# A change to a kernel

A Trainium2 kernel in Tile for eight cores. Each change is traced through the code before it is run; then its result is given, and at the end why.

## The inputs

From the reference program:

~~~python
D_MODEL = 1024
BATCH = 1
SEQ = 1024
DEPTH = 2
N_A_LAYERS = DEPTH // 2
N_B_LAYERS = DEPTH - N_A_LAYERS
INNER_A = 2 * D_MODEL
HEADS_A = 4
HEAD_DIM_A = INNER_A // HEADS_A
QKV_BLOCK = 4
CONV_K = 4
CHUNK = 64
HEAD_DIM_B = 128
HEADS_B = D_MODEL // HEAD_DIM_B
INNER_B = HEADS_B * HEAD_DIM_B
GROUPS_B = ((128, 1), (512, 4), (2048, 16))
N_GROUPS_B = len(GROUPS_B)
BLOCK_B = 128
ALPHA = (2 * DEPTH) ** 0.25
BETA = (8 * DEPTH) ** -0.25
LN_EPS = 1e-5
kernel_name = 'yoco_mlstm_dilated_swa_deepnorm'
_drawn_inputs = setup_float32
def setup_float32(seed: int = 0) -> dict:
    key = jax.random.key(0)
    ks = jax.random.split(key, 20)
    nrm = jax.random.normal
    f32 = jnp.float32
    x = nrm(ks[0], (BATCH, SEQ, D_MODEL), f32)
    ln_g = 1.0 + 0.02 * nrm(ks[1], (DEPTH, D_MODEL), f32)
    ln_b = 0.02 * nrm(ks[2], (DEPTH, D_MODEL), f32)
    a_w_in = nrm(ks[3], (N_A_LAYERS, D_MODEL, 3 * INNER_A), f32) * D_MODEL ** -0.5
    a_conv_w = nrm(ks[4], (N_A_LAYERS, CONV_K, INNER_A), f32) * CONV_K ** -0.5
    a_conv_b = 0.02 * nrm(ks[5], (N_A_LAYERS, INNER_A), f32)
    nblk = INNER_A // QKV_BLOCK
    a_wq = nrm(ks[6], (N_A_LAYERS, nblk, QKV_BLOCK, QKV_BLOCK), f32) * QKV_BLOCK ** -0.5
    a_wk = nrm(ks[7], (N_A_LAYERS, nblk, QKV_BLOCK, QKV_BLOCK), f32) * QKV_BLOCK ** -0.5
    a_wv = nrm(ks[8], (N_A_LAYERS, nblk, QKV_BLOCK, QKV_BLOCK), f32) * QKV_BLOCK ** -0.5
    a_w_if = nrm(ks[9], (N_A_LAYERS, 3 * INNER_A, 2 * HEADS_A), f32) * (3 * INNER_A) ** -0.5
    a_b_if = jnp.concatenate([0.1 * nrm(ks[10], (N_A_LAYERS, HEADS_A), f32),
                              jnp.linspace(3.0, 6.0, HEADS_A, dtype=f32)[None]
                              + 0.1 * nrm(ks[11], (N_A_LAYERS, HEADS_A), f32)], axis=-1)
    a_gn_g = 1.0 + 0.02 * nrm(ks[12], (N_A_LAYERS, INNER_A), f32)
    a_skip = 1.0 + 0.02 * nrm(ks[13], (N_A_LAYERS, INNER_A), f32)
    a_w_out = nrm(ks[14], (N_A_LAYERS, INNER_A, D_MODEL), f32) * INNER_A ** -0.5 * BETA
    b_w_kv = nrm(ks[15], (D_MODEL, 2 * N_GROUPS_B * INNER_B), f32) * D_MODEL ** -0.5
    b_w_in = nrm(ks[16], (N_B_LAYERS, D_MODEL, (N_GROUPS_B + 1) * INNER_B), f32) * D_MODEL ** -0.5
    b_w_out = nrm(ks[17], (N_B_LAYERS, INNER_B, D_MODEL), f32) * INNER_B ** -0.5 * BETA
    return {'x': x, 'ln_g': ln_g, 'ln_b': ln_b, 'a_w_in': a_w_in, 'a_conv_w': a_conv_w, 'a_conv_b': a_conv_b,
            'a_wq': a_wq, 'a_wk': a_wk, 'a_wv': a_wv, 'a_w_if': a_w_if, 'a_b_if': a_b_if, 'a_gn_g': a_gn_g,
            'a_skip': a_skip, 'a_w_out': a_w_out, 'b_w_kv': b_w_kv, 'b_w_in': b_w_in, 'b_w_out': b_w_out}
def setup_float32(seed=0):
    import zlib
    import numpy as np
    out = dict(_drawn_inputs(seed))
    spreads = {}
    factors = {'a_conv_b': 7.979, 'a_gn_g': 8.0, 'a_skip': 8.0}
    for name, (base, spread) in spreads.items():
        noise = np.random.default_rng([zlib.crc32(name.encode()), seed]).standard_normal(out[name].shape)
        drawn = base * np.exp(spread * noise) if base else spread * noise
        out[name] = __import__('jax').numpy.asarray(drawn.astype(out[name].dtype))
    for name, factor in factors.items():
        out[name] = (out[name] * factor).astype(out[name].dtype)
    return out
def setup_inputs():
    return {k: jnp.asarray(v).astype(jnp.bfloat16) for k, v in setup_float32(0).items()}
~~~

## The kernel

This version passes the check below.

~~~python
from contextlib import ExitStack
import numpy as np
import ml_dtypes
from concourse import mybir
import concourse.bass as bass
from concourse.replica_groups import get_hbm_peer
F32 = mybir.dt.float32
BF = mybir.dt.bfloat16
ACT = mybir.ActivationFunctionType
OP = mybir.AluOpType
AX = mybir.AxisListType
ENG = mybir.EngineType
GROUPS = [list(range(8))]
ALPHA = float((2 * 2) ** 0.25)
LN_EPS = 1e-5
NEG = -1e30
DIL = (1, 4, 16)
LNEXP = "natural_log_exp_and_others"
SILU = "silu_and_others"
def input_shard_spec():
    return {}
def _bias_table():
    t = np.zeros((8, 128, 3, 256), np.float32)
    p = np.arange(128)[:, None]
    c = np.arange(256)[None, :]
    for h in range(8):
        slope = 2.0 ** -(h + 1)
        for g, dil in enumerate(DIL):
            if g < 2:
                j = p + 128 - c
                ok = (j >= 0) & (j <= 128)
            else:
                j = 32 + p // 4 - c // 4
                ok = (j >= 0) & (p % 4 == c % 4)
            t[h, :, g] = np.where(ok, -slope * (j * dil), NEG)
    return t.astype(ml_dtypes.bfloat16)
def _perm_tables():
    p = np.arange(128)[:, None]
    q = np.arange(128)[None, :]
    fwd = np.zeros((128, 4, 128), np.float32)
    for c in range(4):
        fwd[:, c] = (q % 4 == c) & (q // 4 == p % 32)
    bwd = fwd.transpose(2, 1, 0).copy()
    tmask = np.zeros((128, 4, 4), np.float32)
    tmask[np.arange(128), :, np.arange(128) // 32] = 1.0
    return np.concatenate([fwd.reshape(128, -1), bwd.reshape(128, -1), tmask.reshape(128, -1)], 1).astype(ml_dtypes.bfloat16)
def _const_table():
    ident = np.eye(128, dtype=np.float32)
    bd = np.zeros((128, 32, 4), np.float32)
    bd[np.arange(128), np.arange(128) // 4] = 1.0
    return np.concatenate([ident, bd.reshape(128, 128)], 1).astype(ml_dtypes.bfloat16)
def _core_table():
    t = np.zeros((8, 128, 265), np.float32)
    row = np.arange(128) % 8
    for c in range(8):
        h = c // 2
        t[c, :, 0:128] = (row == h)[:, None]
        t[c, :, 128:256] = (row == 4 + h)[:, None]
        t[c, :, 256 + (c // 2) * 2:256 + (c // 2) * 2 + 2] = 0.5
        t[c, 8:16, 264] = -1.0
    return t.astype(ml_dtypes.bfloat16)
def kernel(tc, ins, outs):
    nc = tc.nc
    pid = nc.partition_id()
    own = pid * 256
    hb = pid * 128
    x_d = ins["x"][0]
    w_in = ins["a_w_in"][0].rearrange("(k p) (g c) -> p k g c", p=128, g=3)
    bias_tab = nc.inline_tensor(_bias_table(), name="bias_tab")
    perm_tab = nc.inline_tensor(_perm_tables(), name="perm_tab")
    const_tab = nc.inline_tensor(_const_table(), name="const_tab")
    core_tab = nc.inline_tensor(_core_table(), name="core_tab")
    with (
        tc.sbuf_pool(name="per", bufs=1) as per,
        tc.sbuf_pool(name="wk", bufs=2) as wk,
        tc.psum_pool(name="pmm", bufs=4) as pmm,
        tc.psum_pool(name="pac", bufs=2) as pac,
        tc.psum_pool(name="psm", bufs=2) as psm,
        tc.manual_schedule(engines={ENG.PE, ENG.Activation, ENG.SP}),
        ExitStack() as stack,
    ):
        def T(shape, dt, name, tag=None):
            return per.tile(shape, dt, name=name, tag=tag or name)
        early_cm = tc.sbuf_pool(name="early", bufs=1)
        early = early_cm.__enter__()
        def E(shape, dt, name):
            return early.tile(shape, dt, name=name)
        xT = T([128, 2, 8, 512], BF, "xT")
        w_own = E([128, 8, 256], BF, "w_own")
        w_zo = T([128, 8, 2, 256], BF, "w_zo")
        const = T([128, 256], BF, "const")
        core = T([128, 265], BF, "core")
        prow = E([6, 256], BF, "prow")
        lrow = E([32, 128], BF, "lrow")
        wqk = E([128, 2, 3, 4], BF, "wqk")
        wif = E([128, 3, 2, 8], BF, "wif")
        bif = T([16, 1], BF, "bif")
        gng = T([128, 256], BF, "gng")
        wifv = ins["a_w_if"][0].rearrange("(s r) g -> s r g", s=3)
        for i in range(2):
            nc.scalar.dma_start(out=w_own[:, 4 * i:4 * i + 4, :], in_=w_in[:, 4 * i:4 * i + 4, 0, bass.ds(own, 256)])
        nc.gpsimd.dma_start(out=const[:], in_=const_tab[:, :])
        nc.gpsimd.dma_start(out=prow[0:4, :], in_=ins["a_conv_w"][0][:, bass.ds(own, 256)])
        for i, nm in enumerate(("a_conv_b", "a_skip")):
            nc.gpsimd.dma_start(out=prow[4 + i:5 + i, :], in_=ins[nm][0:1, bass.ds(own, 256)])
        for tb in range(2):
            for k in range(8):
                q = nc.scalar if k % 2 else nc.sync
                q.dma_start_transpose(out=xT[:, tb, k, :], in_=x_d[tb * 512:tb * 512 + 512, k * 128:(k + 1) * 128])
        for i, nm in enumerate(("a_wq", "a_wk", "a_wv")):
            nc.gpsimd.dma_start(out=wqk[:, :, i, :], in_=ins[nm][0].rearrange("n i j -> (n i) j")[bass.ds(own, 256), :].rearrange("(c p) j -> p c j", p=128))
        for s in range(3):
            nc.gpsimd.dma_start(out=wif[:, s], in_=wifv[s, bass.ds(own, 256), :].rearrange("(c p) g -> p c g", p=128))
        nc.gpsimd.dma_start(out=core[:], in_=core_tab[bass.ds(pid, 1), :, :].rearrange("o p a -> (o p) a"))
        for d in range(2):
            nc.gpsimd.dma_start(out=bif[8 * d:8 * d + 8, :], in_=ins["a_b_if"][0].rearrange("(g o) -> g o", o=1))
        nc.sync.dma_start(out=w_zo[:, :, 0, :], in_=w_in[:, :, 1, bass.ds(own, 256)])
        nc.sync.dma_start(out=w_zo[:, :, 1, :], in_=w_in[:, :, 2, bass.ds(own, 256)])
        for i, nm in enumerate(("ln_g", "ln_b")):
            nc.sync.dma_start(out=lrow[16 * i:16 * i + 16, :], in_=ins[nm].rearrange("l (c p) -> (l c) p", p=128))
        nc.sync.dma_start(out=gng[:], in_=ins["a_gn_g"][0][bass.ds(own, 256)].partition_broadcast(128))
        xTo = T([128, 2, 8, 64], BF, "xTo")
        for H in range(2):
            nc.sync.dma_start(out=xTo[:, H], in_=xT[:, H, :, bass.ds(pid * 64, 64)])
        wout = [T([128, 16, 1024], BF, "woutA", "wout"), None]
        wB = T([128, 8, 10, 128], BF, "wB")
        bias = T([128, 3, 256], BF, "bias")
        perm = T([128, 1040], BF, "perm")
        queued = []
        def bulk(out, in_):
            d = nc.sync.dma_start(out=out, in_=in_)
            if len(queued) >= 2:
                tc.add_manual_dep(d.ins, queued[-2].ins.name,
                                  mybir.DependencyInfo(mybir.DependencyClass.Sync, mybir.DependencyReason.DATA),
                                  reason="bulk load in flight")
            queued.append(d)
        ident = const[:, 0:128]
        bdm = const[:, 128:256]
        gsel = core[:, 0:256].rearrange("p (a b) -> p a b", a=2)
        pmk = T([128, 8], F32, "pmk")
        nm16 = T([16, 1], F32, "nm16")
        nc.scalar.preload_act_table_set(SILU)
        onesm = T([128, 128], BF, "onesm")
        nc.vector.memset(onesm[:], 1.0)
        onesd = T([128, 128], BF, "onesd")
        nc.vector.memset(onesd[:], 1.0 / 1024)
        zeros = T([128, 512], BF, "zeros")
        nc.vector.memset(zeros[:], 0.0)
        one1 = T([1, 1], F32, "one1")
        nc.vector.memset(one1[:], 1.0)
        epsb = T([128, 1], F32, "epsb")
        nc.vector.memset(epsb[:], LN_EPS)
        xm = E([128, 2, 1032], BF, "xm")
        nc.vector.memset(xm[:, :, 0:8], 0.0)
        xc = E([128, 2, 1024], BF, "xc")
        prm = T([128, 2, 6], F32, "prm")
        lnf = T([128, 2, 2, 8], F32, "lnf")
        pp6 = psm.tile([128, 2, 6], BF, tag="sm", name="pp6")
        for c in range(2):
            nc.tensor.transpose(pp6[:, c, :], prow[:, c * 128:c * 128 + 128], ident[0:6, 0:6])
        nc.vector.tensor_copy(prm[:], pp6[:])
        pxs = [pmm.tile([128, 512], F32, tag="mm", name="pxm%d" % c) for c in range(4)]
        def xm_mm(tb, k):
            for c in range(2):
                nc.tensor.matmul(pxs[2 * tb + c][:], lhsT=w_own[:, k, c * 128:c * 128 + 128],
                                 rhs=xT[:, tb, k, :], start=(k == 0), stop=(k == 7))
        def xm_copy(tb):
            nc.scalar.copy(xm[:, 0, 8 + tb * 512:520 + tb * 512], pxs[2 * tb][:])
            nc.vector.tensor_copy(xm[:, 1, 8 + tb * 512:520 + tb * 512], pxs[2 * tb + 1][:])
        dg = E([128, 2, 4, 128], BF, "dg")
        for c in range(2):
            for kk in range(4):
                nc.vector.tensor_scalar(dg[:, c, kk, :], ident, prm[:, c, kk:kk + 1], None, OP.mult)
        def conv_pe(c, tb):
            a = pac.tile([128, 512], F32, tag="ac", name="cvp")
            for kk in range(4):
                o = 5 + kk + tb * 512
                nc.tensor.matmul(a[:], lhsT=dg[:, c, kk, :], rhs=xm[:, c, o:o + 512], start=(kk == 0), stop=(kk == 3))
            nc.scalar.activation(xc[:, c, tb * 512:(tb + 1) * 512], a[:], ACT.Silu, bias=prm[:, c, 4:5])
        def conv(c, tb):
            a = early.tile([128, 512], F32, tag="cva", name="cva", bufs=2)
            o = 8 + tb * 512
            nc.vector.tensor_scalar(a[:], xm[:, c, o:o + 512], prm[:, c, 3:4], None, OP.mult)
            for kk in range(3):
                s = o - 3 + kk
                nc.vector.scalar_tensor_tensor(a[:], xm[:, c, s:s + 512], prm[:, c, kk:kk + 1], a[:], OP.mult, OP.add)
            return a
        def conv_act(c, tb, a):
            nc.scalar.activation(xc[:, c, tb * 512:(tb + 1) * 512], a[:], ACT.Silu, bias=prm[:, c, 4:5])
        MT = E([128, 2, 3, 128], BF, "MT")
        for c in range(2):
            nc.vector.tensor_tensor(
                MT[:, c].rearrange("p s (n j) -> p s n j", j=4),
                bdm.rearrange("p (o n j) -> p o n j", o=1, j=4).broadcast_to([128, 3, 32, 4]),
                wqk[:, c].rearrange("p s (o j) -> p s o j", o=1).broadcast_to([128, 3, 32, 4]), OP.mult)
        wif16 = E([128, 3, 2, 2, 8], BF, "wif16")
        nc.vector.tensor_copy(wif16[:].rearrange("p s c d g -> p (s c) d g"),
                              wif[:].rearrange("p s c (o g) -> p (s c) o g", o=1).broadcast_to([128, 6, 2, 8]))
        nc.vector.tensor_copy(nm16[:], core[0:16, 264:265])
        nc.vector.tensor_copy(pmk[:], core[:, 256:264])
        bif8 = T([16, 1], F32, "bif8")
        nc.vector.tensor_scalar(bif8[:], bif[:], 0.125, None, OP.mult)
        skd = T([128, 2, 128], BF, "skd")
        for c in range(2):
            nc.vector.tensor_scalar(skd[:, c, :], ident, prm[:, c, 5:6], None, OP.mult)
        for k in range(8):
            xm_mm(0, k)
        xm_copy(0)
        for k in range(4):
            xm_mm(1, k)
        M = E([128, 2, 3, 128], BF, "M")
        for c in range(2):
            pt = psm.tile([128, 3, 128], BF, tag="sm", name="ptM")
            for s in range(3):
                nc.tensor.transpose(pt[:, s, :], MT[:, c, s, :], ident)
            nc.vector.tensor_copy(M[:, c], pt[:])
        for c in range(2):
            conv_pe(c, 0)
        weff = T([128, 2, 2, 16], BF, "weff")
        pw = psm.tile([128, 2, 2, 16], F32, tag="sm", name="pw")
        w16 = lambda s, c: wif16[:, s, c].rearrange("p d g -> p (d g)")
        for c in range(2):
            nc.tensor.matmul(pw[:, c, 0, :], lhsT=MT[:, c, 0, :], rhs=w16(0, c), start=True, stop=False)
            nc.tensor.matmul(pw[:, c, 0, :], lhsT=MT[:, c, 1, :], rhs=w16(1, c), start=False, stop=True)
            nc.tensor.matmul(pw[:, c, 1, :], lhsT=MT[:, c, 2, :], rhs=w16(2, c), start=True, stop=True)
        nc.vector.tensor_copy(weff[:], pw[:])
        for k in range(4, 8):
            xm_mm(1, k)
        th = T([128, 8, 256], BF, "th")
        gz = T([128, 8, 256], BF, "gz")
        sxz = T([128, 8, 256], BF, "sxz")
        def zo_mm(tb):
            pz = pmm.tile([128, 512], F32, tag="mm", name="pz")
            for k in range(8):
                nc.tensor.matmul(pz[:], lhsT=xT[:, tb // 4, k, (tb % 4) * 128:(tb % 4) * 128 + 128],
                                 rhs=w_zo[:, k].rearrange("p a b -> p (a b)"), start=(k == 0), stop=(k == 7))
            return pz
        def zo_act(tb, pz):
            zs = wk.tile([128, 256], BF, tag="zs", name="zs", bufs=4)
            nc.scalar.activation(zs[:], pz[:, 0:256], ACT.Silu)
            nc.scalar.activation(th[:, tb, :], pz[:, 256:512], ACT.Tanh, scale=0.5)
            nc.gpsimd.tensor_tensor(gz[:, tb, :], zs[:], gng[:], OP.mult)
            return zs
        def zo_skip(tb, zs):
            nc.vector.tensor_tensor(sxz[:, tb, :], sxz[:, tb, :], zs[:], OP.mult)
        gsend = E([16, 1024], BF, "gsend")
        gall = [E([128, 512], BF, "gall%d" % H) for H in range(2)]
        qk = T([128, 2, 2, 4, 512], BF, "qk", "qk")
        def gates(tb):
            ts = slice(tb * 512, tb * 512 + 512)
            pg = psm.tile([16, 512], F32, tag="sm", name="pg")
            for c in range(2):
                nc.tensor.matmul(pg[:], lhsT=weff[:, c, 0, :], rhs=xc[:, c, ts], start=(c == 0), stop=False)
                nc.tensor.matmul(pg[:], lhsT=weff[:, c, 1, :], rhs=xm[:, c, 8 + tb * 512:520 + tb * 512], start=False, stop=(c == 1))
            gf = early.tile([16, 512], F32, tag="gf", name="gf")
            nc.vector.tensor_scalar(gf[:], pg[:], bif8[:], None, OP.add)
            gh = early.tile([16, 512], BF, tag="gh", name="gh")
            nc.vector.tensor_copy(gh[:], gf[:])
            nc.vector.scalar_tensor_tensor(gsend[:, ts], gh[:], nm16[:], gf[:], OP.mult, OP.add)
            for c in range(2):
                pq = pmm.tile([128, 512], F32, tag="mm", name="pq")
                nc.tensor.matmul(pq[:], lhsT=M[:, c, 0, :], rhs=xc[:, c, ts], start=True, stop=True)
                nc.scalar.copy(qk[:, tb, 0, c, :], pq[:])
                pk = pmm.tile([128, 512], F32, tag="mm", name="pk")
                nc.tensor.matmul(pk[:], lhsT=M[:, c, 1, :], rhs=xc[:, c, ts], start=True, stop=True)
                nc.scalar.mul(qk[:, tb, 0, 2 + c, :], pk[:], 512.0 ** -0.5)
            with tc.collective(replica_groups=GROUPS, shared_outs=[gall[tb][:], qk[:, tb, 1]], sems=2) as cc:
                r0, r1 = cc.sems
                cc.remote_dma_broadcast_einops(gall[tb][:], gsend[:, ts], remote_sem=r0, repeat="R p f -> S (R p) f")
                cc.wait_inc(r0, 16, acquire=[gall[tb][:]])
                for arm in tc.SwitchCoreId([ENG.Pool], n=128):
                    peer = get_hbm_peer(arm.pa)
                    cc.remote_dma(qk[:, tb, 1], qk[:, tb, 0], remote_sem=r1, pid=peer.peer_pid, routing_id=peer.peer_routing_id,
                                  dma_engine_mask=peer.peer_dma_mask)
                cc.wait_inc(r1, 16, acquire=[qk[:, tb, 1]])
        V = T([128, 8, 264], BF, "V")
        nc.gpsimd.memset(V[:, :, 256:264], 1.0)
        def vskip(tb):
            pv = pmm.tile([128, 512], F32, tag="mm", name="pv")
            for c in range(2):
                nc.tensor.matmul(pv[:, c * 128:c * 128 + 128], lhsT=xm[:, c, 8 + tb * 128:136 + tb * 128], rhs=M[:, c, 2, :], start=True, stop=True)
            for c in range(2):
                nc.tensor.matmul(pv[:, 256 + c * 128:384 + c * 128], lhsT=xc[:, c, tb * 128:tb * 128 + 128], rhs=skd[:, c, :], start=True, stop=True)
            nc.scalar.copy(V[:, tb, 0:256], pv[:, 0:256])
            nc.vector.tensor_copy(sxz[:, tb, :], pv[:, 256:512])
        FM = T([128, 2, 1024], F32, "FM", "FM")
        Fr, Mr = FM[:, 0], FM[:, 1]
        Gcol = T([128, 8], F32, "Gcol")
        enm = T([128, 8], F32, "enm")
        def gaterows(H):
            ts = slice(H * 512, H * 512 + 512)
            pf = pmm.tile([128, 512], F32, tag="mm", name="pf")
            nc.tensor.matmul(pf[:], lhsT=gsel[:, 1, :], rhs=gall[H][:], start=True, stop=True)
            pi = pmm.tile([128, 512], F32, tag="mm", name="pi")
            nc.tensor.matmul(pi[:], lhsT=gsel[:, 0, :], rhs=gall[H][:], start=True, stop=True)
            a = early.tile([128, 512], F32, tag="ga", name="ga", bufs=2)
            nc.scalar.activation(a[:], pf[:], ACT.Abs)
            mf = early.tile([128, 512], F32, tag="gm", name="gm", bufs=2)
            nc.vector.tensor_scalar(mf[:], pf[:], 0.0, None, OP.min)
            nc.scalar.activation(a[:], a[:], ACT.Exp, scale=-1.0)
            nc.scalar.activation(a[:], a[:], ACT.Ln, bias=1.0)
            nc.vector.tensor_tensor_scan(Fr[:, ts], mf[:], a[:], 0.0 if H == 0 else Fr[:, 511:512], OP.add, OP.subtract)
            G = early.tile([128, 512], F32, tag="gg", name="gg", bufs=2)
            nc.vector.tensor_tensor(G[:], pi[:], Fr[:, ts], OP.subtract)
            nc.vector.tensor_tensor_scan(Mr[:, ts], G[:], G[:], 0.0 if H == 0 else Mr[:, 511:512], OP.max, OP.max)
            return G
        def gatecols(H, G):
            pc = psm.tile([128, 8], F32, tag="sm", name="pc")
            for b in range(4):
                nc.tensor.matmul(pc[:, b:b + 1], lhsT=G[0:1, b * 128:b * 128 + 128], rhs=one1[:], start=True, stop=True)
            for b in range(4):
                o = H * 512 + b * 128
                nc.tensor.matmul(pc[:, 4 + b:5 + b], lhsT=Fr[0:1, o:o + 128], rhs=one1[:], start=True, stop=False)
                nc.tensor.matmul(pc[:, 4 + b:5 + b], lhsT=Mr[0:1, o:o + 128], rhs=one1[:], start=False, stop=True)
            nc.vector.tensor_copy(Gcol[:, 4 * H:4 * H + 4], pc[:, 0:4])
            nc.scalar.activation(enm[:, 4 * H:4 * H + 4], pc[:, 4:8], ACT.Exp, scale=-1.0)
        gates(0)
        xm_copy(1)
        cv = [conv(c, 1) for c in range(2)]
        pz0 = zo_mm(0)
        zs = [zo_act(0, pz0)]
        pz1 = zo_mm(1)
        conv_act(0, 1, cv[0])
        zs.append(zo_act(1, pz1))
        conv_act(1, 1, cv[1])
        gates(1)
        nc.scalar.preload_act_table_set(LNEXP)
        G0 = gaterows(0)
        for tb in range(2):
            vskip(tb)
        pz2 = zo_mm(2)
        pz3 = zo_mm(3)
        nc.scalar.preload_act_table_set(SILU)
        zs.append(zo_act(2, pz2))
        zs.append(zo_act(3, pz3))
        for tb in range(2, 4):
            vskip(tb)
        for tb in range(4):
            zo_skip(tb, zs[tb])
        nc.scalar.preload_act_table_set(LNEXP)
        gatecols(0, G0)
        wA = ins["a_w_out"][0].rearrange("(k p) c -> p k c", p=128)
        for i in range(8):
            bulk(wout[0][:, 2 * i:2 * i + 2, :], wA[:, 2 * i:2 * i + 2, :])
        bin_ = ins["b_w_in"][0].rearrange("(k p) (g c) -> p k g c", p=128, g=4)
        bkv = ins["b_w_kv"].rearrange("(k p) (g c) -> p k g c", p=128, g=6)
        srcs = []
        for g in range(3):
            srcs += [(g, bin_[:, :, g, bass.ds(hb, 128)]), (3 + g, bkv[:, :, 2 * g, bass.ds(hb, 128)])]
        srcs += [(9, bin_[:, :, 3, bass.ds(hb, 128)])]
        srcs += [(6 + g, bkv[:, :, 2 * g + 1, bass.ds(hb, 128)]) for g in range(3)]
        for wi, src in srcs[:7]:
            bulk(wB[:, :, wi, :], src)
        bulk(bias[:], bias_tab[bass.ds(pid, 1), :, :, :].rearrange("o p a b -> (o p) a b"))
        bulk(perm[:], perm_tab[:, :])
        for wi, src in srcs[7:]:
            bulk(wB[:, :, wi, :], src)
        SCt = T([128, 12, 512], BF, "SCt", "SC")
        SC = [SCt[:, 0:4], SCt[:, 4:12]]
        uu = [T([128, 4, 256], F32, "uu%d" % H) for H in range(2)]
        def scores(H):
            for sb in range(4 * H + 4):
                t0 = max(sb - 4 * H, 0) * 128
                w = 512 - t0
                tt = slice(H * 512 + t0, H * 512 + 512)
                Wt = wk.tile([128, 512], F32, tag="Wt", name="Wt", bufs=3)
                if sb >= 4 * H:
                    nc.vector.tensor_scalar(Wt[:, :w], Mr[:, tt], Gcol[:, sb:sb + 1], 0.0, OP.subtract, OP.max)
                    nc.scalar.activation(Wt[:, :w], Wt[:, :w], ACT.Exp, scale=-1.0)
                    nc.gpsimd.affine_select(out=Wt[:, :128], in_=Wt[:, :128], pattern=[[1, 128]], compare_op=OP.is_ge,
                                            fill=0.0, base=0, channel_multiplier=-1)
                else:
                    nc.scalar.activation(Wt[:, :w], Mr[:, tt], ACT.Exp, scale=-1.0, bias=Gcol[:, sb:sb + 1])
                psc = pmm.tile([128, 512], F32, tag="mm", name="psc")
                for i, (who, c) in enumerate(((0, 0), (0, 1), (1, 0), (1, 1))):
                    nc.tensor.matmul(psc[:, :w], lhsT=qk[:, sb // 4, who, 2 + c, (sb % 4) * 128:(sb % 4) * 128 + 128],
                                     rhs=qk[:, H, who, c, t0:512], start=(i == 0), stop=(i == 3))
                nc.vector.tensor_tensor(SC[H][:, sb, t0:512], psc[:, :w], Wt[:, :w], OP.mult)
        mvs = [None, None]
        def pv_b(H, b):
            if b == 0:
                mvs[H] = (wk.tile([128, 4, 2], F32, tag="mv", name="mv"), wk.tile([128, 4, 1], F32, tag="den", name="den"))
            mv, den = mvs[H]
            tb = 4 * H + b
            pn = pac.tile([128, 264], F32, tag="ac", name="pn")
            for sb in range(tb + 1):
                nc.tensor.matmul(pn[:, 0:257], lhsT=SC[H][:, sb, b * 128:b * 128 + 128], rhs=V[:, sb, 0:257],
                                 start=(sb == 0), stop=(sb == tb))
            nc.vector.scalar_tensor_tensor(uu[H][:, b, :], th[:, tb, :], 1.0, pn[:, 0:256], OP.add, OP.mult)
            nc.vector.tensor_copy(den[:, b, :], pn[:, 256:257])
            bs = wk.tile([128, 6], F32, tag="bs", name="bs")
            nc.vector.bn_stats(bs[:], uu[H][:, b, :])
            nc.vector.bn_aggr(mv[:, b, :], bs[:])
        def pv_send(H):
            mv, den = mvs[H]
            r2 = wk.tile([128, 4, 1], F32, tag="r2", name="r2")
            nc.vector.scalar_tensor_tensor(den[:], den[:], -1.0, den[:], OP.mult, OP.max)
            nc.vector.tensor_tensor(den[:, :, 0], den[:, :, 0], enm[:, 4 * H:4 * H + 4], OP.max)
            nc.vector.reciprocal(r2[:], den[:])
            nc.vector.tensor_scalar(r2[:], r2[:], 0.5, None, OP.mult)
            sq = wk.tile([128, 4, 1], F32, tag="sq", name="sq")
            snd = T([128, 4, 2], F32, "snd%d" % H)
            nc.vector.tensor_tensor(sq[:], mv[:, :, 0:1], mv[:, :, 0:1], OP.mult)
            nc.vector.tensor_tensor(sq[:], sq[:], mv[:, :, 1:2], OP.add)
            nc.vector.tensor_tensor(sq[:], sq[:], r2[:], OP.mult)
            nc.vector.tensor_tensor(snd[:, :, 1:2], sq[:], r2[:], OP.mult)
            nc.vector.tensor_tensor(snd[:, :, 0:1], mv[:, :, 0:1], r2[:], OP.mult)
            sall = T([128, 8, 8], F32, "sall%d" % H)
            with tc.collective(replica_groups=GROUPS, shared_outs=[sall[:]], sems=1) as cc:
                (recv,) = cc.sems
                cc.remote_dma_broadcast_einops(sall[:], snd[:].rearrange("p a b -> p (a b)"), remote_sem=recv, repeat="R p f -> S p R f")
                cc.wait_inc(recv, 16, acquire=[sall[:]])
            return r2, sall
        def gnorm(H, r2, sall):
            sm = wk.tile([128, 8, 8], F32, tag="sms", name="sms")
            nc.vector.tensor_tensor(sm[:], sall[:], pmk[:].rearrange("p (r o) -> p r o", o=1).broadcast_to([128, 8, 8]), OP.mult)
            ss = wk.tile([128, 4, 2], F32, tag="ss", name="ss")
            nc.vector.tensor_reduce(ss[:].rearrange("p a b -> p (a b)"), sm[:].rearrange("p r x -> p x r"), AX.X, OP.add)
            va = wk.tile([128, 4, 1], F32, tag="va", name="va")
            nc.vector.tensor_tensor(va[:], ss[:, :, 0:1], ss[:, :, 0:1], OP.mult)
            nc.vector.tensor_tensor(va[:], ss[:, :, 1:2], va[:], OP.subtract)
            nc.vector.tensor_scalar(va[:], va[:], 0.0, None, OP.max)
            nc.scalar.activation(va[:], va[:], ACT.Ln, bias=epsb[:])
            nc.scalar.activation(va[:], va[:], ACT.Exp, scale=-0.5)
            ac = wk.tile([128, 4, 2], F32, tag="acf", name="acf")
            nc.vector.tensor_tensor(ac[:, :, 0:1], va[:], r2[:], OP.mult)
            nc.vector.tensor_tensor(ac[:, :, 1:2], ss[:, :, 0:1], va[:], OP.mult)
            nc.vector.tensor_scalar(ac[:, :, 1:2], ac[:, :, 1:2], -1.0, None, OP.mult)
            yT = L([128, 2, 512], BF, "yT%d" % H)
            pt = psm.tile([128, 2, 4, 128], BF, tag="sm", name="pty")
            for b in range(4):
                tb = 4 * H + b
                hn = late.tile([128, 256], BF, tag="hn", name="hn", bufs=4)
                nc.scalar.activation(hn[:], uu[H][:, b, :], ACT.Identity, scale=ac[:, b, 0:1], bias=ac[:, b, 1:2])
                nc.vector.tensor_tensor(hn[:], hn[:], gz[:, tb, :], OP.mult)
                nc.vector.tensor_tensor(hn[:], hn[:], sxz[:, tb, :], OP.add)
                for c in range(2):
                    nc.tensor.transpose(pt[:, c, b, :], hn[:, c * 128:c * 128 + 128], ident)
            nc.scalar.copy(yT[:, 0], pt[:, 0].rearrange("p b t -> p (b t)"))
            nc.vector.tensor_copy(yT[:, 1], pt[:, 1].rearrange("p b t -> p (b t)"))
            ya = L([128, 8, 2, 64], BF, "ya%d" % H)
            with tc.collective(replica_groups=GROUPS, shared_outs=[ya[:]], sems=1) as cc:
                (recv,) = cc.sems
                cc.remote_dma_broadcast_einops(ya[:], yT[:], remote_sem=recv, rearrange="R p k (S f) -> S p R k f")
                cc.wait_inc(recv, 16, acquire=[ya[:]])
            return ya
        def op_mm(layer, yall, nct, res):
            po = pac.tile([128, 8, 64], F32, tag="ac", name="po")
            for oc in range(8):
                for k in range(nct):
                    nc.tensor.matmul(po[:, oc, :], lhsT=wout[layer][:, k, oc * 128:oc * 128 + 128], rhs=yall(k),
                                     start=(k == 0), stop=(k == nct - 1))
            r = late.tile([128, 8, 64], F32, tag="lr", name="lr", bufs=2)
            nc.vector.scalar_tensor_tensor(r[:], res, ALPHA, po[:], OP.mult, OP.add)
            rb = late.tile([128, 2, 8, 64], BF, tag="lrb", name="lrb", bufs=2)
            nc.vector.tensor_copy(rb[:, 0], r[:])
            nc.scalar.activation(rb[:, 1], r[:], ACT.Square)
            return r, rb
        def op_ln(r, rb):
            ps = psm.tile([128, 2, 64], F32, tag="sm", name="ps")
            for i in range(2):
                for oc in range(8):
                    nc.tensor.matmul(ps[:, i, :], lhsT=onesd[:], rhs=rb[:, i, oc, :], start=(oc == 0), stop=(oc == 7))
            st = late.tile([128, 4, 64], F32, tag="lst", name="lst", bufs=2)
            nc.vector.tensor_copy(st[:, 0:2], ps[:])
            nc.vector.tensor_tensor(st[:, 2], st[:, 0], st[:, 0], OP.mult)
            nc.vector.tensor_tensor(st[:, 2], st[:, 1], st[:, 2], OP.subtract)
            nc.vector.tensor_scalar(st[:, 2], st[:, 2], 0.0, None, OP.max)
            nc.scalar.activation(st[:, 3], st[:, 2], ACT.Ln, bias=epsb[:])
            nc.scalar.activation(st[:, 3], st[:, 3], ACT.Exp, scale=-0.5)
            nc.vector.tensor_tensor(r[:], r[:], st[:, 0:1, :].broadcast_to([128, 8, 64]), OP.subtract)
            nc.vector.tensor_tensor(r[:], r[:], st[:, 3:4, :].broadcast_to([128, 8, 64]), OP.mult)
            return r
        def affine(dst, r, layer):
            bc = lambda i: lnf[:, i, layer, :].rearrange("p (c o) -> p c o", o=1).broadcast_to([128, 8, 64])
            nc.vector.tensor_tensor(r[:], r[:], bc(0), OP.mult)
            nc.vector.tensor_tensor(dst, r[:], bc(1), OP.add)
        def x1_send(H, r):
            x1b = x1own[H]
            affine(x1b[:], r, 0)
            with tc.collective(replica_groups=GROUPS, shared_outs=[x1T[:, H]], sems=1) as cc:
                (recv,) = cc.sems
                cc.remote_dma_broadcast_einops(x1T[:, H], x1b[:], remote_sem=recv, repeat="R p k f -> S p k (R f)")
                cc.wait_inc(recv, 16, acquire=[x1T[:, H]])
        x1own = [T([128, 8, 64], BF, "x1own%d" % H) for H in range(2)]
        scores(0)
        G1 = gaterows(1)
        for tb in range(4, 8):
            vskip(tb)
        ptl = psm.tile([128, 32], BF, tag="sm", name="ptl")
        nc.tensor.transpose(ptl[:], lrow[:], ident[0:32, 0:32])
        nc.vector.tensor_copy(lnf[:], ptl[:].rearrange("p (a b c) -> p a b c", a=2, b=2))
        gatecols(1, G1)
        early_cm.__exit__(None, None, None)
        late = stack.enter_context(tc.sbuf_pool(name="late", bufs=1, reuse_waits="tile"))
        def L(shape, dt, name, tag=None):
            return late.tile(shape, dt, name=name, tag=tag or name)
        for b in range(4):
            pv_b(0, b)
        g0 = pv_send(0)
        scores(1)
        pz4 = zo_mm(4)
        ya0 = gnorm(0, *g0)
        nc.scalar.preload_act_table_set(SILU)
        zo_skip(4, zo_act(4, pz4))
        for tb in range(5, 8):
            zo_skip(tb, zo_act(tb, zo_mm(tb)))
        nc.scalar.preload_act_table_set(LNEXP)
        x1T = T([128, 2, 8, 512], BF, "x1T", "xT")
        r0 = op_mm(0, lambda k: ya0[:, k // 2, k % 2, :], 16, xTo[:, 0])
        pv_b(1, 0)
        pv_b(1, 1)
        x1_send(0, op_ln(*r0))
        pv_b(1, 2)
        pv_b(1, 3)
        g1 = pv_send(1)
        qk4 = T([128, 4, 1024], BF, "qk4", "w_zo")
        qk2 = L([128, 2, 1024], BF, "qk2")
        qB = [qk4[:, 0], qk4[:, 1], qk2[:, 0]]
        kB = [qk4[:, 2], qk4[:, 3], qk2[:, 1]]
        vB = [L([128, 2, 4, 128], BF, "vB%d" % g) for g in range(3)]
        zB = L([128, 1024], BF, "zB")
        def qcols(t, g, H, i):
            if g == 0:
                return t[:, H * 512 + i * 128:H * 512 + i * 128 + 128]
            return t[:, H * 512:H * 512 + 512].rearrange("p (u r) -> p r u", r=4)[:, i, :]
        def kcols(t, g, H, i):
            if g == 0:
                s = H * 512 + i * 128
                return t[:, max(s - 128, 0):s + 128], (256 if s else 128)
            return t[:, 0:(H + 1) * 512].rearrange("p (u r) -> p r u", r=4)[:, i, :], 128 * (H + 1)
        fwd = lambda c: perm[:, c * 128:c * 128 + 128]
        bwd = lambda c: perm[:, 512 + c * 128:512 + c * 128 + 128]
        tmask = perm[:, 1024:1040].rearrange("p (c t) -> p c t", c=4)
        outr = outs[0][0].rearrange("(h r p) f -> h p r f", h=2, p=64)
        def proj_qk(H, gs):
            hs = slice(H * 512, H * 512 + 512)
            for g in gs:
                for dst, wi, sc in ((qB[g], g, 128.0 ** -0.5), (kB[g], 3 + g, 1.0)):
                    pp = pmm.tile([128, 512], F32, tag="mm", name="pp")
                    for k in range(8):
                        nc.tensor.matmul(pp[:], lhsT=wB[:, k, wi, :], rhs=x1T[:, H, k, :], start=(k == 0), stop=(k == 7))
                    if wi < 3:
                        nc.scalar.mul(dst[:, hs], pp[:], sc)
                    else:
                        nc.vector.tensor_copy(dst[:, hs], pp[:])
        def scoresB(H):
            Ssb = T([128, 3, 4, 256], F32, "Ssb", "SC")
            mx = wk.tile([128, 3, 4], BF, tag="mx", name="mx")
            for g in range(3):
                for i in range(4):
                    kap, n = kcols(kB[g], g, H, i)
                    ps = pmm.tile([128, 256], F32, tag="mm", name="psB")
                    nc.tensor.matmul(ps[:, :n], lhsT=ident, rhs=bias[:, g, 256 - n:256], start=True, stop=False)
                    nc.tensor.matmul(ps[:, :n], lhsT=qcols(qB[g], g, H, i), rhs=kap, start=False, stop=True)
                    nc.vector.tensor_scalar(Ssb[:, g, i, :n], ps[:, :n], 0.0, -3e38, OP.add, OP.max, accum_out=mx[:, g, i:i + 1])
            m12 = wk.tile([128, 4], BF, tag="m12", name="m12")
            nc.vector.tensor_tensor(m12[:], mx[:, 1, :], mx[:, 2, :], OP.max)
            am = wk.tile([128, 4, 4], BF, tag="am", name="am")
            nc.vector.tensor_tensor(am[:], tmask, m12[:].rearrange("p (c o) -> p c o", o=1).broadcast_to([128, 4, 4]), OP.mult)
            return Ssb, mx, am
        def max1(mx, am):
            pb = psm.tile([128, 4], F32, tag="sm", name="pb")
            for c in range(4):
                nc.tensor.matmul(pb[:], lhsT=fwd(c), rhs=am[:, c, :], start=(c == 0), stop=(c == 3))
            M0 = wk.tile([128, 4], BF, tag="M0", name="M0")
            nc.vector.tensor_tensor(M0[:], mx[:, 0, :], pb[:], OP.max)
            nM = wk.tile([128, 2, 4], F32, tag="nM", name="nM")
            nc.vector.tensor_scalar(nM[:, 0, :], M0[:], -1.0, None, OP.mult)
            return M0, nM
        def max2(M0, nM):
            pb2 = psm.tile([128, 4, 4], F32, tag="sm", name="pb2")
            for c in range(4):
                nc.tensor.matmul(pb2[:, c, :], lhsT=bwd(c), rhs=M0[:], start=True, stop=True)
            t2 = wk.tile([128, 4, 4], F32, tag="t2", name="t2")
            nc.vector.tensor_tensor(t2[:], pb2[:], tmask, OP.mult)
            nc.vector.tensor_reduce(nM[:, 1, :], t2[:], AX.X, OP.add, negate=True)
        def proj_z(H):
            hs = slice(H * 512, H * 512 + 512)
            pp = pmm.tile([128, 512], F32, tag="mm", name="pzB")
            for k in range(8):
                nc.tensor.matmul(pp[:], lhsT=wB[:, k, 9, :], rhs=x1T[:, H, k, :], start=(k == 0), stop=(k == 7))
            nc.vector.tensor_scalar(zB[:, hs], pp[:], -60.0, None, OP.max)
            ez = late.tile([128, 512], F32, tag="ez", name="ez", bufs=2)
            nc.scalar.activation(ez[:], zB[:, hs], ACT.Exp, scale=-1.0)
            return ez
        def proj_v0(H):
            X = x1T[:, H]
            pp = pmm.tile([128, 4, 128], F32, tag="mm", name="pvB")
            for i in range(4):
                for k in range(8):
                    nc.tensor.matmul(pp[:, i, :], lhsT=X[:, k, i * 128:i * 128 + 128], rhs=wB[:, k, 6, :], start=(k == 0), stop=(k == 7))
            nc.vector.tensor_copy(vB[0][:, H], pp[:])
        def proj_v12(H, i2):
            X = x1T[:, H]
            pp = pmm.tile([128, 2, 256], F32, tag="mm", name="pvB2")
            for i in range(2):
                for k in range(8):
                    nc.tensor.matmul(pp[:, i, :], lhsT=qcols(X[:, k, :], 1, 0, 2 * i2 + i), rhs=wB[:, k, 7:9, :].rearrange("p a b -> p (a b)"), start=(k == 0), stop=(k == 7))
            nc.vector.tensor_copy(vB[1][:, H, 2 * i2:2 * i2 + 2], pp[:, :, 0:128])
            nc.scalar.copy(vB[2][:, H, 2 * i2:2 * i2 + 2], pp[:, :, 128:256])
        def exps(H, Ssb, nM):
            P = T([128, 3, 4, 256], BF, "P%d" % H, "FM")
            for g in range(3):
                for i in range(4):
                    _, n = kcols(kB[g], g, H, i)
                    nc.scalar.activation(P[:, g, i, :n], Ssb[:, g, i, :n], ACT.Exp, bias=nM[:, min(g, 1), i:i + 1])
            return P
        def pv(H, P):
            PT = late.tile([128, 3, 4, 2, 128], BF, tag="PT", name="PT")
            for g in range(3):
                pt = psm.tile([128, 4, 2, 128], BF, tag="sm", name="ptP")
                for i in range(4):
                    _, n = kcols(kB[g], g, H, i)
                    for j in range(n // 128):
                        nc.tensor.transpose(pt[:, i, 2 - n // 128 + j, :], P[:, g, i, j * 128:j * 128 + 128], ident)
                lo = 0 if H else 1
                if g == 0 and not H:
                    nc.vector.tensor_copy(PT[:, g, 0, 1, :], pt[:, 0, 1, :])
                    nc.vector.tensor_copy(PT[:, g, 1:4], pt[:, 1:4])
                else:
                    nc.vector.tensor_copy(PT[:, g, :, lo:2, :], pt[:, :, lo:2, :])
            dn = pac.tile([128, 512], F32, tag="ac", name="dn")
            oT = pac.tile([128, 512], F32, tag="ac", name="oT")
            for which, acc in ((0, dn), (1, oT)):
                nc.tensor.matmul(acc[:], lhsT=onesm[:], rhs=zeros[:], start=True, stop=False)
                for g in range(3):
                    for i in range(4):
                        _, n = kcols(kB[g], g, H, i)
                        for j in range(2 - n // 128, 2):
                            if g == 0:
                                kt = H * 4 + i - 1 + j
                                v = vB[0][:, kt // 4, kt % 4, :]
                            else:
                                v = vB[g][:, H - 1 + j, i, :]
                            nc.tensor.matmul(qcols(acc, g, 0, i), lhsT=(v if which else onesm[:]), rhs=PT[:, g, i, j, :],
                                             start=False, stop=(g == 2 and i == 3 and j == 1))
            return dn, oT
        def yout(H, dn, oT, ez):
            hs = slice(H * 512, H * 512 + 512)
            rd = late.tile([128, 512], F32, tag="rd", name="rd", bufs=1)
            nc.vector.scalar_tensor_tensor(rd[:], ez[:], 1.0, dn[:], OP.add, OP.mult)
            nc.scalar.activation(rd[:], rd[:], ACT.Ln)
            nc.scalar.activation(rd[:], rd[:], ACT.Exp, scale=-1.0)
            nc.vector.tensor_tensor(rd[:], rd[:], zB[:, hs], OP.mult)
            yB = L([128, 512], BF, "yB%d" % H, "ya%d" % H)
            nc.vector.tensor_tensor(yB[:], oT[:], rd[:], OP.mult)
            yb = L([128, 8, 64], BF, "yb%d" % H)
            with tc.collective(replica_groups=GROUPS, shared_outs=[yb[:]], sems=1) as cc:
                (recv,) = cc.sems
                cc.remote_dma_broadcast_einops(yb[:], yB[:], remote_sem=recv, rearrange="R p (S f) -> S p R f")
                cc.wait_inc(recv, 16, acquire=[yb[:]])
            return yb
        def final(H, r):
            x2b = L([128, 8, 64], BF, "x2b%d" % H)
            affine(x2b[:], r, 1)
            pt = psm.tile([64, 8, 128], BF, tag="sm", name="pto")
            for oc in range(8):
                nc.tensor.transpose(pt[:, oc, :], x2b[:, oc, :], ident)
            fin = L([64, 1024], BF, "fin%d" % H, "yT%d" % H)
            nc.scalar.copy(fin[:], pt[:].rearrange("p a b -> p (a b)"))
            fall = T([64, 8, 1024], BF, "fall%d" % H, "qk")
            with tc.collective(replica_groups=GROUPS, shared_outs=[fall[:]], sems=1) as cc:
                (recv,) = cc.sems
                cc.remote_dma_broadcast_einops(fall[:], fin[:], remote_sem=recv, repeat="R p f -> S p R f")
                cc.wait_inc(recv, 16, acquire=[fall[:]])
            nc.sync.dma_start(out=outr[H], in_=fall[:])
        proj_qk(0, (0, 1))
        ya1 = gnorm(1, *g1)
        proj_qk(0, (2,))
        r1 = op_mm(0, lambda k: ya1[:, k // 2, k % 2, :], 16, xTo[:, 1])
        wout[1] = T([128, 16, 1024], BF, "woutB", "wout")
        wBo = ins["b_w_out"][0].rearrange("(k p) c -> p k c", p=128)
        for i in range(4):
            bulk(wout[1][:, 2 * i:2 * i + 2, :], wBo[:, 2 * i:2 * i + 2, :])
        ez0 = proj_z(0)
        x1_send(1, op_ln(*r1))
        S0, mx0, am0 = scoresB(0)
        proj_v0(0)
        M00, nM0 = max1(mx0, am0)
        proj_v12(0, 0)
        max2(M00, nM0)
        proj_v12(0, 1)
        P0 = exps(0, S0, nM0)
        proj_qk(1, (0, 1, 2))
        dn0, oT0 = pv(0, P0)
        yb0 = yout(0, dn0, oT0, ez0)
        S1, mx1, am1 = scoresB(1)
        ez1 = proj_z(1)
        M01, nM1 = max1(mx1, am1)
        r0 = op_mm(1, lambda k: yb0[:, k, :], 8, x1own[0][:])
        max2(M01, nM1)
        P1 = exps(1, S1, nM1)
        proj_v0(1)
        proj_v12(1, 0)
        proj_v12(1, 1)
        dn1, oT1 = pv(1, P1)
        yb1 = yout(1, dn1, oT1, ez1)
        final(0, op_ln(*r0))
        final(1, op_ln(*op_mm(1, lambda k: yb1[:, k, :], 8, x1own[1][:])))
~~~

## The check

Each version is built for the chip and then run in the instruction-level simulator with its race detector on. The run must end, and the outputs must be finite and agree with the reference within bounds. A version can fail by a data race, a semaphore race, a deadlock, NaN or inf, wrong values, a read of memory that it has not written, or a refusal by the build. The simulator fills memory that was never written with NaN and refuses most reads of bytes that still belong to an earlier tile. Tile gives a tile its slot at its first write; tiles of one tag take their slots in the order in which the code first writes them, while other ready work may be reordered; a deadlock over slots is found when the kernel is built.

## Change 1, to the kernel above

~~~diff
--- before.py
+++ after.py
@@ -97,32 +97,30 @@
         bif = T([16, 1], BF, "bif")
         gng = T([128, 256], BF, "gng")
         wifv = ins["a_w_if"][0].rearrange("(s r) g -> s r g", s=3)
-        for i in range(2):
-            nc.scalar.dma_start(out=w_own[:, 4 * i:4 * i + 4, :], in_=w_in[:, 4 * i:4 * i + 4, 0, bass.ds(own, 256)])
+        xn = T([128, 8, 1024], BF, "xn", "wout")
+        xv = x_d.rearrange("(a p) d -> p a d", p=128)
+        for i in range(4):
+            nc.sync.dma_start(out=xn[:, 2 * i:2 * i + 2, :], in_=xv[:, 2 * i:2 * i + 2, :])
+            if i == 1:
+                nc.scalar.dma_start(out=w_own[:], in_=w_in[:, :, 0, bass.ds(own, 256)])
+        nc.scalar.dma_start(out=w_zo[:, :, 0, :], in_=w_in[:, :, 1, bass.ds(own, 256)])
+        nc.scalar.dma_start(out=w_zo[:, :, 1, :], in_=w_in[:, :, 2, bass.ds(own, 256)])
         nc.gpsimd.dma_start(out=const[:], in_=const_tab[:, :])
         nc.gpsimd.dma_start(out=prow[0:4, :], in_=ins["a_conv_w"][0][:, bass.ds(own, 256)])
         for i, nm in enumerate(("a_conv_b", "a_skip")):
             nc.gpsimd.dma_start(out=prow[4 + i:5 + i, :], in_=ins[nm][0:1, bass.ds(own, 256)])
-        for tb in range(2):
-            for k in range(8):
-                q = nc.scalar if k % 2 else nc.sync
-                q.dma_start_transpose(out=xT[:, tb, k, :], in_=x_d[tb * 512:tb * 512 + 512, k * 128:(k + 1) * 128])
         for i, nm in enumerate(("a_wq", "a_wk", "a_wv")):
             nc.gpsimd.dma_start(out=wqk[:, :, i, :], in_=ins[nm][0].rearrange("n i j -> (n i) j")[bass.ds(own, 256), :].rearrange("(c p) j -> p c j", p=128))
+        nc.gpsimd.dma_start(out=core[:], in_=core_tab[bass.ds(pid, 1), :, :].rearrange("o p a -> (o p) a"))
         for s in range(3):
-            nc.gpsimd.dma_start(out=wif[:, s], in_=wifv[s, bass.ds(own, 256), :].rearrange("(c p) g -> p c g", p=128))
-        nc.gpsimd.dma_start(out=core[:], in_=core_tab[bass.ds(pid, 1), :, :].rearrange("o p a -> (o p) a"))
+            nc.sync.dma_start(out=wif[:, s], in_=wifv[s, bass.ds(own, 256), :].rearrange("(c p) g -> p c g", p=128))
         for d in range(2):
-            nc.gpsimd.dma_start(out=bif[8 * d:8 * d + 8, :], in_=ins["a_b_if"][0].rearrange("(g o) -> g o", o=1))
-        nc.sync.dma_start(out=w_zo[:, :, 0, :], in_=w_in[:, :, 1, bass.ds(own, 256)])
-        nc.sync.dma_start(out=w_zo[:, :, 1, :], in_=w_in[:, :, 2, bass.ds(own, 256)])
+            nc.sync.dma_start(out=bif[8 * d:8 * d + 8, :], in_=ins["a_b_if"][0].rearrange("(g o) -> g o", o=1))
         for i, nm in enumerate(("ln_g", "ln_b")):
             nc.sync.dma_start(out=lrow[16 * i:16 * i + 16, :], in_=ins[nm].rearrange("l (c p) -> (l c) p", p=128))
         nc.sync.dma_start(out=gng[:], in_=ins["a_gn_g"][0][bass.ds(own, 256)].partition_broadcast(128))
         xTo = T([128, 2, 8, 64], BF, "xTo")
-        for H in range(2):
-            nc.sync.dma_start(out=xTo[:, H], in_=xT[:, H, :, bass.ds(pid * 64, 64)])
-        wout = [T([128, 16, 1024], BF, "woutA", "wout"), None]
+        wout = [None, None]
         wB = T([128, 8, 10, 128], BF, "wB")
         bias = T([128, 3, 256], BF, "bias")
         perm = T([128, 1040], BF, "perm")
@@ -160,6 +158,13 @@
             nc.tensor.transpose(pp6[:, c, :], prow[:, c * 128:c * 128 + 128], ident[0:6, 0:6])
         nc.vector.tensor_copy(prm[:], pp6[:])
         pxs = [pmm.tile([128, 512], F32, tag="mm", name="pxm%d" % c) for c in range(4)]
+        def x_tr(t):
+            pt = psm.tile([128, 8, 128], BF, tag="sm", name="ptx")
+            for k in range(8):
+                nc.tensor.transpose(pt[:, k, :], xn[:, t, k * 128:k * 128 + 128], ident)
+            o = (t % 4) * 128
+            nc.vector.tensor_copy(xT[:, t // 4, 0:4, o:o + 128], pt[:, 0:4])
+            nc.scalar.copy(xT[:, t // 4, 4:8, o:o + 128], pt[:, 4:8])
         def xm_mm(tb, k):
             for c in range(2):
                 nc.tensor.matmul(pxs[2 * tb + c][:], lhsT=w_own[:, k, c * 128:c * 128 + 128],
@@ -203,11 +208,13 @@
         skd = T([128, 2, 128], BF, "skd")
         for c in range(2):
             nc.vector.tensor_scalar(skd[:, c, :], ident, prm[:, c, 5:6], None, OP.mult)
+        for t in range(4):
+            x_tr(t)
         for k in range(8):
             xm_mm(0, k)
         xm_copy(0)
-        for k in range(4):
-            xm_mm(1, k)
+        for t in range(4, 6):
+            x_tr(t)
         M = E([128, 2, 3, 128], BF, "M")
         for c in range(2):
             pt = psm.tile([128, 3, 128], BF, tag="sm", name="ptM")
@@ -224,7 +231,9 @@
             nc.tensor.matmul(pw[:, c, 0, :], lhsT=MT[:, c, 1, :], rhs=w16(1, c), start=False, stop=True)
             nc.tensor.matmul(pw[:, c, 1, :], lhsT=MT[:, c, 2, :], rhs=w16(2, c), start=True, stop=True)
         nc.vector.tensor_copy(weff[:], pw[:])
-        for k in range(4, 8):
+        for t in range(6, 8):
+            x_tr(t)
+        for k in range(8):
             xm_mm(1, k)
         th = T([128, 8, 256], BF, "th")
         gz = T([128, 8, 256], BF, "gz")
@@ -339,6 +348,9 @@
             zo_skip(tb, zs[tb])
         nc.scalar.preload_act_table_set(LNEXP)
         gatecols(0, G0)
+        for H in range(2):
+            nc.sync.dma_start(out=xTo[:, H], in_=xT[:, H, :, bass.ds(pid * 64, 64)])
+        wout[0] = T([128, 16, 1024], BF, "woutA", "wout")
         wA = ins["a_w_out"][0].rearrange("(k p) c -> p k c", p=128)
         for i in range(8):
             bulk(wout[0][:, 2 * i:2 * i + 2, :], wA[:, 2 * i:2 * i + 2, :])
~~~

### Trace

1. Hunks in order.
 (a) The prologue loads change. The two `w_own` loads become one on `nc.scalar`, and both `w_zo` loads move from sync to scalar. The 16 DMA transposes into `xT` go. A new tile `xn` [128,8,1024] BF under tag "wout" is filled by four sync loads. `wif` and `bif` move from gpsimd to sync. The `xTo` loads and the `woutA` tile leave this place, and `wout = [None, None]`.
 (b) New `x_tr(t)`: a psm tile `ptx`, tag "sm", eight transposes and two copies into `xT`.
 (c) `x_tr(0..3)` come before `xm_mm(0, k)`; `x_tr(4..5)` replace the first half of `xm_mm(1, k)`.
 (d) `x_tr(6..7)` and all eight `xm_mm(1, k)` follow `pw`.
 (e) After `gatecols(0, G0)`: the `xTo` loads and the `woutA` tile.

2. Layout of `xn`. `xv = x_d.rearrange("(a p) d -> p a d", p=128)` puts token a*128+p at partition p, index a. Trip i=0 writes a=0,1; i=3 writes a=6,7, so all eight are covered. The source is [128,2,1024] with 2 KiB runs, bf16 to bf16, so HWDGE needs no cast. `ins["x"][0]` is 1024 by 1024, which matches.

3. Does `x_tr` rebuild the same `xT`? The removed transpose put feature k*128+p, token tb*512+j at `xT[p, tb, k, j]`. For t=0, k=0: `xn[:, 0, 0:128]` is token by feature; transposed, `pt[p, 0, q]` is feature p, token q, stored at `xT[:, 0, 0, 0:128]`. For t=5, k=6: features 768..895, tokens 640..767, stored at tb 1, o=128, which is token 512+128. For t=7: tb 1, o=384..511. The copies cover k 0:4 and 4:8, so every byte of `xT` is written before `xm_mm` and `zo_mm` read it. Transposes do not round.

4. PSUM legality. `ptx` is 8*128*2 = 2048 bytes, exactly one bank. Input, identity and output are all BF. The Trainium skill's PSUM page warns that 2-byte transposes write pairs of slots and clear the bank's bits. Each output run is 128 elements, unit step, starting at a multiple of 256 bytes, so every pair is an aligned word; the bits do not matter because nothing accumulates in this bank while `ptx` holds it. The next accumulating users, `pw` and `pg`, open with `start=True`. Pools remain 4+2+2 = 8 banks.

5. Bank collision: DVE reads `pt[:, 0:4]` and ACT reads `pt[:, 4:8]` of one bank. The skill says that two engines reading one bank and quadrant collide, so an order is needed. Both reads are accesses to the same tile `ptx`, and Tile's bank tracker serializes same-bank pairs of two engines within a tensor. ACT's copy therefore follows DVE's, and the next tile in that slot waits for both. The transposes precede both through read-after-write.

6. Can the "sm" slots deadlock? First writes in code order are pp6, ptx0..3, ptx4, ptx5, ptM, ptM, pw, ptx6, ptx7, pg. All are first written by PE, which is manually scheduled in that same order. ptx1 needs pp6's slot or ptx0's: pp6 is released by the `prm` copy on DVE, ptx0 by its two copies. ACT's list before them holds three DMA issues and the SILU preload; nothing in it waits for a later PE instruction. ptx4 needs ptx2 or ptx3 released; their ACT copies stand before `xm_copy(0)`. The first ptM needs ptx4's or another freed slot; the ptx4 copy on ACT stands after `xm_copy(0)`, which waits for `xm_mm(0, 7)`, earlier on PE. No cycle appears.

7. The later part: `conv_pe(c, 0)` reads `xm[:, c, 5:520]` at most, written by the memset and `xm_copy(0)`, not by `xm_copy(1)`. Its Silu on ACT follows the ptx5 copy, which depends on PE work ahead of the conv. `x_tr(6)` waits for ptM or `pw` slots, freed by DVE copies that depend on earlier PE work. ptx6 and ptx7 copies on ACT follow the conv Silus, whose matmuls are earlier. `xm_mm(1, 0..7)` then runs with `start=(k == 0)` and `stop=(k == 7)` intact.

8. The mm slots: `pxs` hold four banks. `xm_copy(0)` frees two before `gates(0)`, whose `pq` and `pk` reuse those while pxs[2] and pxs[3] await `xm_copy(1)`. `gates(0)` copies each out on ACT before asking for more, so those two banks suffice.

9. Tag "wout", one slot: `xn` is 16 KiB, `woutA` and `woutB` 32 KiB each. Does a later, larger tile fit? Slots of a tag are sized to the maximum, so the slot stays at 32 KiB and the total is unchanged. First-write order is `xn`, `woutA`, `woutB`, as in the code.

10. Is `xn` alive when `woutA` overwrites it? Its only readers are the transposes in `x_tr`, the last being t=7 on PE. The first `bulk(wout[0]...)` needs the release, hence that PE instruction. SP waits there, but PE, to reach t=7, needs `xn`, `const`, `prow` and the early weights, all issued earlier on SP or on other queues. `op_mm(0, ...)` reads `wout[layer]` at call time, after the assignment, so `None` is never used.

11. `xTo` moved: it reads `xT` across both H, after all `x_tr` copies, with Tile's wait on DVE and ACT. Its first consumer is `op_mm(0, ..., xTo[:, 0])`, later. `x1T` takes tag "xT" and is written only in `x1_send` through a collective naming it in `shared_outs`, so `xT`'s release must include the `xTo` loads and the last `zo_mm(7)`. Both stand earlier in the code.

12. Moved loads: `wif[:, s]` gets [128,2,8], `bif` [8,1] twice, all bf16 to bf16, legal on sync. Their readers (`wif16`, `bif8`) come after in the code. `w_own[:]` takes [128,8,256], equal to the old two halves; the `w_zo` halves cover a=0 and a=1. Descriptor counts are about a hundred per engine, far below 65,535. Removing the DMA transposes also removes two HWDGE transposing streams; no remaining access relied on waits from them.

13. Weighing. No fault is found. The riskiest new access is `woutA`'s DMA over `xn`'s bytes, closed by the tag's slot release after the `x_tr(7)` transposes; next is the split DVE and ACT read of one PSUM bank, closed by the ordering within tile `ptx`. The forecast is that the version passes, with the tag's growth from 16 to 32 KiB as the main residue.

Verdict before the run: it passes the check (chance of passing: 90 in 100).

### Result

The version passed the check.

## Why change 1 passed

A near version read memory that it had not written, or went out of bounds:

~~~text
concourse.bass_interp.WorkerFailure: Worker process crashed during simulation: 1 (exit code 1), 2 (exit code 1), 3 (exit code 1), 4 (exit code 1), 5 (exit code 1), 6 (exit code 1), 7 (exit code 1), 8 (exit code 1)
Worker 1 raised RuntimeError: Attempt to read data for sbuf tensor xT_121 (id: 6) accessed memory that's uninitialized
(The other workers' errors are in this exception's `raised`, and on stderr.)
~~~

From that version to this one:

~~~diff
--- before.py
+++ after.py
@@ -121,6 +121,4 @@
         nc.sync.dma_start(out=gng[:], in_=ins["a_gn_g"][0][bass.ds(own, 256)].partition_broadcast(128))
         xTo = T([128, 2, 8, 64], BF, "xTo")
-        for H in range(2):
-            nc.sync.dma_start(out=xTo[:, H], in_=xT[:, H, :, bass.ds(pid * 64, 64)])
         wout = [None, None]
         wB = T([128, 8, 10, 128], BF, "wB")
@@ -351,4 +349,6 @@
         nc.scalar.preload_act_table_set(LNEXP)
         gatecols(0, G0)
+        for H in range(2):
+            nc.sync.dma_start(out=xTo[:, H], in_=xT[:, H, :, bass.ds(pid * 64, 64)])
         wout[0] = T([128, 16, 1024], BF, "woutA", "wout")
         wA = ins["a_w_out"][0].rearrange("(k p) c -> p k c", p=128)
~~~

The place most easily broken is where `xT` gets its bytes. Before the change, DMA transposes issued above the `xTo` loads filled it. Now `x_tr` fills it: PE transposes of `xn`, then `nc.vector.tensor_copy(xT[:, t // 4, 0:4, o:o + 128], pt[:, 0:4])` and a `nc.scalar.copy` for 4:8, traced well below the prologue.

The near version kept `nc.sync.dma_start(out=xTo[:, H], in_=xT[:, H, :, bass.ds(pid * 64, 64)])` in the prologue. Tile derives read-after-write from accesses already traced, so a read traced before its writers has nothing to wait for. The message fits: "sbuf tensor xT_121 ... uninitialized". It does not print the reading instruction, but the two versions differ only in where the two `xTo` loads stand, so the early `xTo` load is the reader.

Here the same loads stand after `gatecols(0, G0)`, below `x_tr(0)` to `x_tr(7)`. The eight calls write 128 columns each, four per half, k 0:4 and 4:8, so both halves are full. The first use, `xTo[:, 0]` in `op_mm`, is later still, and `x1T`, which takes the "xT" tag, is created later.

`woutA` over `xn` is likewise safe: it is first written after the transposes that read `xn`.

On a chip. No chip run of this version is shown, and a pass in the simulator leaves that open.

The trace in hindsight. The forecast was right. Steps 3 and 11 decided it: step 3 shows all of `xT` written, and step 11 places the moved `xTo` read "after all `x_tr` copies". Step 13 is where the trace went astray: "the tag's growth from 16 to 32 KiB" is false, since "wout" already held the 32 KiB `woutA`, as step 9 itself says ("the total is unchanged"). Its riskiest place, `woutA` over `xn`, is real but not where the near version broke. Step 8 says `pq` and `pk` use two free banks; four such tiles pass through them, each copied out on ACT, so the count holds. The build, which finds deadlocks over slots, settles the slot-cycle doubts of steps 6 to 8. The bank doubt of step 5 rests on Tile ordering the two copies of `ptx`.

To carry over. When a tile's producer moves later in the code, as from a load to PE transposes, check that every read of that tile, small side loads included, is traced after the new writes.
